# A change to a kernel

A Trainium2 kernel in Tile for eight cores. Each change is traced through the code before it is run; then its result is given, and at the end why.

## The inputs

From the reference program:

~~~python
D_MODEL = 1024
BATCH = 1
SEQ = 1024
DEPTH = 1
N_HEADS = 8
HEAD_DIM = 64
V_DIM = 2 * HEAD_DIM
ATTN_QK = N_HEADS * 2 * HEAD_DIM
ATTN_V = N_HEADS * V_DIM
Q_BLOCK = 128
POOL_WINDOWS = (2, 4, 8, 16)
N_POOL_GROUPS = len(POOL_WINDOWS)
POOL_GROUP_IN = 128
POOL_IN = N_POOL_GROUPS * POOL_GROUP_IN
POOL_GROUP_OUT = D_MODEL // N_POOL_GROUPS
N_BRANCHES = 2
IN_COLS = 2 * ATTN_QK + ATTN_V + POOL_IN + N_BRANCHES * D_MODEL
D_FF = -(-8 * D_MODEL // (3 * 256)) * 256
ALPHA = (2 * DEPTH) ** 0.25
BETA = (8 * DEPTH) ** -0.25
LN_EPS = 1e-5
RMS_EPS = 1e-5
N_MOD = 6
kernel_name = "hybrid_diffattn_multipool_deepnorm_block"
_first_inputs = setup_float32
_drawn_inputs = setup_float32
def setup_float32(seed: int = 0) -> dict:
    key = jax.random.key(0)
    ks = jax.random.split(key, 20)
    n = jax.random.normal
    f32 = jnp.float32
    L, D = DEPTH, D_MODEL
    return {
        "x": n(ks[0], (BATCH, SEQ, D), f32),
        "c": n(ks[1], (BATCH, D), f32),
        "w_ada": n(ks[2], (L, D, N_MOD * D), f32) * (0.5 * D ** -0.5),
        "b_ada": n(ks[3], (L, N_MOD * D), f32) * 0.01,
        "w_in": n(ks[4], (L, D, IN_COLS), f32) * D ** -0.5,
        "lambda_q1": n(ks[5], (L, HEAD_DIM), f32) * 0.1,
        "lambda_k1": n(ks[6], (L, HEAD_DIM), f32) * 0.1,
        "lambda_q2": n(ks[7], (L, HEAD_DIM), f32) * 0.1,
        "lambda_k2": n(ks[8], (L, HEAD_DIM), f32) * 0.1,
        "sub_g": 1.0 + 0.02 * n(ks[9], (L, V_DIM), f32),
        "w_pool": n(ks[10], (L, N_POOL_GROUPS, POOL_GROUP_IN, POOL_GROUP_OUT), f32) * POOL_GROUP_IN ** -0.5,
        "pool_scale": 1.0 + 0.1 * n(ks[11], (L, D), f32),
        "w_out": n(ks[12], (L, D, D), f32) * (BETA * D ** -0.5),
        "ln1_g": 1.0 + 0.02 * n(ks[13], (L, D), f32),
        "ln1_b": 0.02 * n(ks[14], (L, D), f32),
        "w_ffn_in": n(ks[15], (L, D, 2 * D_FF), f32) * D ** -0.5,
        "w_ffn_out": n(ks[16], (L, D_FF, D), f32) * (BETA * D_FF ** -0.5),
        "ln2_g": 1.0 + 0.02 * n(ks[17], (L, D), f32),
        "ln2_b": 0.02 * n(ks[18], (L, D), f32),
    }
def setup_float32(seed=0):
    import zlib
    import numpy as np
    out = dict(_first_inputs(seed))
    spreads = {}
    factors = {'b_ada': 8.0,
     'lambda_q1': 200.0,
     'lambda_k1': 8.0,
     'lambda_q2': 8.0,
     'lambda_k2': 8.0,
     'sub_g': 46.866,
     'pool_scale': 24.286,
     'ln1_g': 21.752,
     'ln1_b': 21.79,
     'ln2_g': 24.916,
     'ln2_b': 24.381,
     'w_ffn_in': 4.001,
     'w_ffn_out': 3.888}
    for name, (base, spread) in spreads.items():
        noise = np.random.default_rng([zlib.crc32(name.encode()), seed]).standard_normal(out[name].shape)
        drawn = base * np.exp(spread * noise) if base else spread * noise
        out[name] = __import__('jax').numpy.asarray(drawn.astype(out[name].dtype))
    for name, factor in factors.items():
        out[name] = (out[name] * factor).astype(out[name].dtype)
    return out
def setup_float32(seed=0):
    import zlib
    import numpy as np
    out = dict(_drawn_inputs(seed))
    spreads = {}
    factors = {'sub_g': 2.883, 'ln1_b': 2.696, 'ln2_g': 2.98, 'ln2_b': 2.963}
    for name, (base, spread) in spreads.items():
        noise = np.random.default_rng([zlib.crc32(name.encode()), seed]).standard_normal(out[name].shape)
        drawn = base * np.exp(spread * noise) if base else spread * noise
        out[name] = __import__('jax').numpy.asarray(drawn.astype(out[name].dtype))
    for name, factor in factors.items():
        out[name] = (out[name] * factor).astype(out[name].dtype)
    return out
def setup_inputs():
    return {k: jnp.asarray(v).astype(jnp.bfloat16) for k, v in setup_float32(0).items()}
~~~

## The kernel

This version passes the check below.

~~~python
import numpy as np
import ml_dtypes
import concourse.bass as bass
import concourse.tile as tile
from concourse import mybir
from concourse.libnrt import PhysicalAddress, get_dma_mask_from_physical, logical_to_physical_core_id
F32 = mybir.dt.float32
BF = mybir.dt.bfloat16
AF = mybir.ActivationFunctionType
OP = mybir.AluOpType
AX = mybir.AxisListType
ALPHA = 2.0 ** 0.25
GROUPS = [list(range(8))]
DFF = 2816
def input_shard_spec():
    all8 = ("core_a", "core_b", "hbm")
    return {
        "c": (None, all8),
        "w_ada": (None, all8, None),
        "w_pool": (None, ("core_a", "core_b"), None, "hbm"),
        "pool_scale": (None, all8),
    }
def _tables():
    bf = ml_dtypes.bfloat16
    ident = np.eye(128, dtype=np.float32).astype(bf)
    qaug = np.zeros((8, 24, 1024), np.float32)
    kaug = np.zeros((8, 24, 1024), np.float32)
    diag = np.zeros((8, 128, 128), np.float32)
    band = np.zeros((8, 128, 5 * 128), np.float32)
    loc = np.arange(128)
    t = np.arange(1024)
    for c in range(8):
        sl = 2.0 ** (-(c + 1))
        for i in range(8):
            cols = slice(128 * i, 128 * (i + 1))
            qaug[c, 3 * i, cols] = sl * loc
            qaug[c, 3 * i + 1, cols] = 1.0
            qaug[c, 3 * i + 2, cols] = 1.0
            for j in range(8):
                sg = float(np.sign(i - j))
                kc = slice(128 * j, 128 * (j + 1))
                kaug[c, 3 * i, kc] = -sg
                kaug[c, 3 * i + 1, kc] = -sl * 128 * abs(i - j)
                kaug[c, 3 * i + 2, kc] = sl * sg * loc
        diag[c] = -sl * np.abs(loc[:, None] - loc[None, :])
        half = (2, 4, 8, 16)[c // 2] // 2
        lo = np.clip(t - half, 0, 1024)
        hi = np.clip(t + half, 0, 1024)
        cnt = (hi - lo).astype(np.float32)
        full = ((t[:, None] >= lo[None, :]) & (t[:, None] < hi[None, :])).astype(np.float32)
        full -= np.diag(cnt)
        full *= 0.5 / cnt[None, :]
        for b, (j, i) in enumerate([(0, 1), (0, 0), (1, 1), (7, 7), (2, 1)]):
            band[c, :, b * 128:(b + 1) * 128] = full[j * 128:(j + 1) * 128, i * 128:(i + 1) * 128]
    return ident, qaug.astype(bf), kaug.astype(bf), diag.astype(bf), band.astype(bf)
def kernel(tc, ins, outs):
    nc = tc.nc
    V, S, T, G, SY = nc.vector, nc.scalar, nc.tensor, nc.gpsimd, nc.sync
    ds = bass.ds
    ident_np, qaug_np, kaug_np, diag_np, band_np = _tables()
    d_ident = nc.inline_tensor(ident_np, name="c_ident")
    d_identf = nc.inline_tensor(np.eye(128, dtype=np.float32), name="c_identf")
    d_qaug = nc.inline_tensor(qaug_np, name="c_qaug")
    d_kaug = nc.inline_tensor(kaug_np, name="c_kaug")
    d_diag = nc.inline_tensor(diag_np, name="c_diag")
    d_band = nc.inline_tensor(band_np, name="c_band")
    out = outs[0]
    x = ins["x"][0]
    E_ = mybir.EngineType
    KB = 1024
    from contextlib import ExitStack
    es = ExitStack()
    with es:
        P = es.enter_context(tc.tile_pool(name="P", bufs=1))
        big = es.enter_context(tc.tile_pool(name="big", bufs=2, space=bass.MemoryType.PSUM))
        sm = es.enter_context(tc.tile_pool(name="sm", bufs=1, space=bass.MemoryType.PSUM))
        D = es.enter_context(tc.tile_pool(name="D", bufs=1, space=bass.MemoryType.DRAM))
        es.enter_context(tc.manual_schedule(engines={E_.PE, E_.DVE, E_.Activation, E_.SP, E_.Pool}))
        def pbig():
            return big.tile([128, 1024], F32, name="pb", tag="pb")
        turn = [0]
        def psm(shape, dt=F32, slot=None):
            if slot is None:
                slot = turn[0] % 4
                turn[0] += 1
            return sm.tile(shape, dt, name=f"ps{slot}", tag=f"ps{slot}")
        blocks = [list(range(a, min(a + 4, 22))) for a in range(0, 22, 4)]
        w1 = [[P.tile([128, 8, 128 * len(b)], BF, name=f"w1_{j}_{g}") for g in range(2)] for j, b in enumerate(blocks)]
        ident = P.tile([128, 128], BF, name="ident")
        xo = P.tile([128, 1024], BF, name="xo")
        modc = P.tile([128, 48], F32, name="modc")
        g1b = P.tile([128, 1024], BF, name="g1b")
        rows = {n: P.tile([128, 1024], BF, name="row_" + n) for n in ("ln1_g", "ln1_b")}
        rv = P.tile([128, 8, 128], BF, name="rv")
        mhalf = P.tile([128, 8], F32, name="mhalf")
        moddr = D.tile([48, 128], BF, name="moddr")
        M_cm = tc.tile_pool(name="M", bufs=1)
        M = M_cm.__enter__()
        E_cm = tc.tile_pool(name="E", bufs=1, side="right")
        E = E_cm.__enter__()
        wada = E.tile([128, 6144], BF, name="wada", offset=0)
        hT = E.tile([128, 8, 1024], BF, name="hT", offset=16 * KB)
        win = [E.tile([128, 8, 128], BF, name=f"win{n}", offset=(32 + 2 * n) * KB) for n in range(3)]
        wug = E.tile([128, 8, 384], BF, name="wug", offset=38 * KB)
        hown = E.tile([128, 8, 128], BF, name="hown", offset=14 * KB)
        xown = E.tile([128, 1024], BF, name="xown", offset=12 * KB)
        wo = E.tile([128, 8, 1024], BF, name="wo", offset=44 * KB)
        cc = M.tile([128, 1], BF, name="cc")
        bad = M.tile([48, 128], BF, name="bad")
        identf = M.tile([128, 128], F32, name="identf")
        qA = M.tile([128, 1024], BF, name="qA")
        qB = M.tile([128, 1024], BF, name="qB")
        kA = M.tile([128, 1024], BF, name="kA")
        kB = M.tile([128, 1024], BF, name="kB")
        diag = M.tile([128, 128], BF, name="diag")
        band = M.tile([128, 640], BF, name="band")
        lamv = M.tile([128, 4, 64], BF, name="lamv")
        subg = M.tile([128, 128], BF, name="subg")
        wp = M.tile([128, 128], BF, name="wp")
        wps = M.tile([128, 128], BF, name="wps")
        psc = M.tile([128, 128], BF, name="psc")
        gsrc = M.tile([128, 16], F32, name="gsrc")
        gall = M.tile([128, 8, 16], F32, name="gall")
        gsrc2 = M.tile([128, 32], F32, name="gsrc2")
        gall2 = M.tile([128, 8, 32], F32, name="gall2")
        colm_cm = tc.collective(replica_groups=GROUPS, shared_outs=[gall[:], gall2[:], rv[:], hT[:]], sems=7)
        colm = colm_cm.__enter__()
        rs1, rs2, rs = colm.sems[0:3]
        wadav = ins["w_ada"][0]
        S.dma_start(out=cc[:], in_=ins["c"][0].rearrange("(p o) -> p o", o=1))
        for h in range(2):
            SY.dma_start(out=wada[:, h * 1024:(h + 1) * 1024], in_=wadav[:, h * 1024:(h + 1) * 1024])
        pid = SY.partition_id()
        pg = G.partition_id()
        SY.dma_start(out=xown[:], in_=x[ds(pid * 128, 128), :])
        S.dma_start(out=ident[:], in_=d_ident[:, :])
        S.dma_start(out=bad[:], in_=ins["b_ada"][0].rearrange("(j p) -> j p", p=128))
        win_v = ins["w_in"][0].rearrange("(k p) c -> p k c", p=128)
        offs = [pid * 128, pid * 128 + 1024, pid * 128 + 2048, (pid // 2) * 128 + 3072, pid * 128 + 3584, pid * 128 + 4608]
        def load_win(n):
            dst = win[n][:] if n < 3 else wug[:, :, (n - 3) * 128:(n - 2) * 128]
            return SY.dma_start(out=dst, in_=win_v[:, :, ds(offs[n], 128)])
        G.memset(mhalf[:], -0.5)
        eps1 = P.tile([128, 1], F32, name="eps1")
        V.memset(eps1[:], 1e-5)
        wz = M.tile([128, 512], BF, name="wz")
        V.memset(wz[:], 0.0)
        eps2 = P.tile([128, 1], F32, name="eps2")
        V.memset(eps2[:], 1e-5 / ALPHA ** 2)
        dum = P.tile([128, 1], F32, name="dum")
        S.activation(dum[:], eps1[:], AF.Tanh)
        for z in (kA, kB, qA, qB):
            V.memset(z[:], 0.0)
        def rsqrt(o, i, eps):
            V.tensor_scalar(o, i, eps, None, OP.add)
            return G.tensor_tensor(o, o, mhalf[:, 0:1], OP.pow)
        def root(o, i, eps):
            S.activation(o, i, AF.Sqrt, bias=eps)
        def act_table(func):
            S.activation(dum[:], eps1[:], func)
        def after(inst, dep):
            tc.add_manual_dep(inst.ins, dep.ins.name, mybir.DependencyInfo(
                mybir.DependencyClass.Sync, mybir.DependencyReason.DATA), reason="keep the DMA queue clear")
        def pidrow(src):
            return src[ds(pg, 1), :, :].rearrange("o r c -> (o r) c")
        G.dma_start(out=kA[64:88, :], in_=pidrow(d_kaug))
        G.dma_start(out=qA[64:88, :], in_=pidrow(d_qaug))
        G.dma_start(out=diag[:], in_=pidrow(d_diag))
        cf = M.tile([128, 1], F32, name="cf")
        ct = M.tile([128, 1], F32, name="ct")
        ca = M.tile([128, 1], BF, name="ca")
        V.tensor_copy(cf[:], cc[:])
        S.activation(ct[:], cf[:], AF.Tanh, scale=0.5)
        V.scalar_tensor_tensor(ct[:], ct[:], 1.0, cf[:], OP.add, OP.mult)
        V.tensor_scalar(ca[:], ct[:], 0.5, None, OP.mult)
        pb_ = psm([128, 48], BF)
        T.transpose(pb_[:], bad[:], ident[0:48, 0:48])
        pm = psm([128, 16])
        for j in range(16):
            T.matmul(pm[:, j:j + 1], wada[:, j * 128:(j + 1) * 128], ca[:], start=True, stop=True)
        gate = V.tensor_copy(gsrc[:], pm[:])
        after(load_win(1), gate)
        load_win(0)
        for n, k in enumerate(("lambda_q1", "lambda_k1", "lambda_q2", "lambda_k2")):
            SY.dma_start(out=lamv[:, n, :], in_=ins[k][0].partition_broadcast(128))
        inc1 = colm.remote_dma_broadcast_einops(gall[:], gsrc[:], remote_sem=rs1, repeat="R p f -> S p R f")
        colm.wait_inc(rs1, inc1, acquire=[gall[:]])
        st0 = M.tile([128, 2, 6], F32, name="st0")
        for h in range(2):
            V.bn_stats(st0[:, h, :], xown[:, h * 512:(h + 1) * 512])
        mv0 = M.tile([128, 2], F32, name="mv0")
        r0 = M.tile([128, 1], F32, name="r0")
        V.bn_aggr(mv0[:], st0[:].rearrange("p a b -> p (a b)"))
        rsqrt(r0[:], mv0[:, 1:2], 1e-5)
        pw = psm([128, 512])
        for n in range(8):
            T.matmul(pw[:], wz[:, 0:128], wz[:], start=True, stop=True)
        pown = [psm([128, 4, 128], BF) for _ in range(2)]
        badT = M.tile([128, 48], F32, name="badT")
        V.tensor_copy(badT[:], pb_[:])
        for n in (1, 4):
            V.tensor_scalar(badT[:, 8 * n:8 * n + 8], badT[:, 8 * n:8 * n + 8], 1.0, None, OP.add)
        for h in range(2):
            hs = slice(h * 512, (h + 1) * 512)
            V.tensor_scalar(xown[:, hs], xown[:, hs], mv0[:, 0:1], r0[:], OP.subtract, OP.mult)
            for k in range(4 * h, 4 * h + 4):
                T.transpose(pown[k % 2][:, k // 2, :], xown[:, k * 128:(k + 1) * 128], ident[:])
        V.tensor_reduce(modc[:, 0:16], gall[:].rearrange("p r j -> p j r"), AX.X, OP.add)
        V.tensor_tensor(modc[:, 0:16], modc[:, 0:16], badT[:, 0:16], OP.add)
        for n in range(10):
            T.matmul(pw[:], wz[:, 0:128], wz[:], start=True, stop=True)
        for n in range(4):
            k = 2 * n
            V.tensor_scalar(hown[:, k, :], pown[0][:, n, :], modc[:, 8 + k:9 + k], modc[:, k:k + 1], OP.mult, OP.add)
            S.activation(hown[:, k + 1, :], pown[1][:, n, :], AF.Identity, bias=modc[:, k + 1:k + 2], scale=modc[:, 9 + k:10 + k])
            inch = colm.remote_dma_broadcast_einops(
                hT[:, k:k + 2, :].rearrange("p k (r t) -> p k r t", r=8), hown[:, k:k + 2, :],
                remote_sem=colm.sems[3 + n], repeat="R p k t -> S p k R t")
            colm.wait_inc(colm.sems[3 + n], inch, acquire=[hT[:, k:k + 2, :]])
        pq0 = psm([128, 512], slot=2)
        pk = [pbig(), pbig()]
        first = None
        for n in range(4):
            for m in range(3):
                for k in (2 * n, 2 * n + 1):
                    rhs = hT[:, k, 512 * (m == 2):512 * (m == 2) + 512]
                    mm = T.matmul(pq0[:] if m == 0 else pk[m - 1][:, 0:512], win[min(m, 1)][:, k, :], rhs, start=(k == 0), stop=(k == 7))
                    if first is None:
                        first = mm
        after(load_win(2), first)
        for n in (3, 4, 5):
            load_win(n)
        G.dma_start(out=kB[0:24, :], in_=pidrow(d_kaug))
        G.dma_start(out=qB[0:24, :], in_=pidrow(d_qaug))
        G.dma_start(out=subg[:], in_=ins["sub_g"][0].partition_broadcast(128))
        G.dma_start(out=psc[:], in_=ins["pool_scale"][0].partition_broadcast(128))
        G.dma_start(out=wp[:], in_=ins["w_pool"][0].rearrange("o c e -> (o c) e"))
        G.dma_start(out=band[:], in_=pidrow(d_band))
        G.dma_start(out=identf[:], in_=d_identf[:, :])
        for h in range(2):
            SY.dma_start(out=wada[:, 2048 + h * 2048:4096 + h * 2048], in_=wadav[:, 2048 + h * 2048:4096 + h * 2048])
        SY.dma_start(out=xo[:], in_=x.rearrange("(p s) d -> p s d", s=8)[:, ds(pid, 1), :].rearrange("p o d -> p (o d)"))
        wov = ins["w_out"][0].rearrange("(k p) n -> p k n", p=128)
        for k in range(0, 8, 2):
            SY.dma_start(out=wo[:, k:k + 2, :], in_=wov[:, k:k + 2, :])
        for n in rows:
            SY.dma_start(out=rows[n][:], in_=ins[n][0].partition_broadcast(128))
        w1v = ins["w_ffn_in"][0].rearrange("(k p) c -> p k c", p=128)
        def load_w1(j, dep=None):
            a = blocks[j][0] * 128
            n = len(blocks[j]) * 128
            for g in range(2):
                for k in range(0, 8, 4):
                    ld = SY.dma_start(out=w1[j][g][:, k:k + 4, :], in_=w1v[:, k:k + 4, g * DFF + a:g * DFF + a + n])
                    if dep is not None:
                        after(ld, dep)
                        dep = None
        lp = M.tile([128, 2, 64], F32, name="lp")
        ls = M.tile([128, 2], F32, name="ls")
        nlam = M.tile([128, 1], F32, name="nlam")
        subh = M.tile([128, 128], BF, name="subh")
        V.tensor_tensor(lp[:, 0, :], lamv[:, 0, :], lamv[:, 1, :], OP.mult)
        V.tensor_tensor(lp[:, 1, :], lamv[:, 2, :], lamv[:, 3, :], OP.mult)
        V.tensor_reduce(ls[:], lp[:], AX.X, OP.add)
        S.activation(ls[:], ls[:], AF.Exp)
        V.tensor_tensor(nlam[:], ls[:, 1:2], ls[:, 0:1], OP.subtract)
        V.tensor_scalar(nlam[:], nlam[:], -0.2, None, OP.add)
        lo, hi = slice(0, 512), slice(512, 1024)
        S.activation(qA[0:64, lo], pq0[0:64, :], AF.Copy, scale=0.125)
        S.activation(kA[0:64, lo], pk[0][0:64, 0:512], AF.Copy)
        V.tensor_copy(kA[0:64, hi], pk[1][0:64, 0:512])
        S.activation(kB[64:128, lo], pk[0][64:128, 0:512], AF.Copy)
        V.tensor_copy(kB[64:128, hi], pk[1][64:128, 0:512])
        S.activation(qB[64:128, lo], pq0[64:128, :], AF.Copy, scale=0.125)
        def q_rest():
            pq1 = psm([128, 512], slot=0)
            for k in range(8):
                T.matmul(pq1[:], win[0][:, k, :], hT[:, k, hi], start=(k == 0), stop=(k == 7))
            S.activation(qA[0:64, hi], pq1[0:64, :], AF.Copy, scale=0.125)
            S.activation(qB[64:128, hi], pq1[64:128, :], AF.Copy, scale=0.125)
        vv = M.tile([128, 8, 128], BF, name="vv")
        uu = M.tile([128, 8, 128], BF, name="uu")
        th = M.tile([128, 8, 256], BF, name="th")
        sgA = M.tile([128, 8, 128], BF, name="sgA")
        pgt = M.tile([128, 8, 128], BF, name="pgt")
        pTs = M.tile([128, 8, 128], BF, name="pTs")
        def vproj(h):
            pv = psm([128, 4, 128], slot=1 + h)
            for j in range(4):
                t = 4 * h + j
                for k in range(8):
                    T.matmul(pv[:, j, :], hT[:, k, t * 128:(t + 1) * 128], win[2][:, k, :], start=(k == 0), stop=(k == 7))
            S.activation(vv[:, 4 * h:4 * h + 4, :], pv[:], AF.Copy)
        def small_prep():
            G.tensor_scalar(subh[:], subg[:], 0.4, None, OP.mult)
            G.tensor_tensor(wps[:], wp[:], psc[:], OP.mult)
        def mod_rest():
            pm2 = psm([128, 32], slot=1)
            for j in range(32):
                T.matmul(pm2[:, j:j + 1], wada[:, (16 + j) * 128:(17 + j) * 128], ca[:], start=True, stop=True)
            dep = S.activation(gsrc2[:], pm2[:], AF.Copy)
            inc2 = colm.remote_dma_broadcast_einops(gall2[:], gsrc2[:], remote_sem=rs2, repeat="R p f -> S p R f")
            colm.wait_inc(rs2, inc2, acquire=[gall2[:]])
            load_w1(0, dep)
            load_w1(1)
        def mod_cols():
            V.tensor_reduce(modc[:, 16:48], gall2[:].rearrange("p r j -> p j r"), AX.X, OP.add)
            V.tensor_tensor(modc[:, 16:48], modc[:, 16:48], badT[:, 16:48], OP.add)
            V.tensor_scalar(modc[:, 16:24], modc[:, 16:24], 1.0 / ALPHA, None, OP.mult)
            V.tensor_scalar(modc[:, 40:48], modc[:, 40:48], 0.5 / ALPHA, None, OP.mult)
        def mod_rows():
            pr_ = psm([48, 128], slot=0)
            T.matmul(pr_[:], modc[:], identf[:], start=True, stop=True)
            mrow = M.tile([48, 128], BF, name="mrow")
            V.tensor_copy(mrow[:], pr_[:])
            SY.dma_start(out=moddr[:], in_=mrow[:])
            SY.dma_start(out=g1b[:], in_=modf[2048:3072].partition_broadcast(128))
        def fold_g1(eng, k):
            eng.tensor_tensor(wo[:, k, 512:1024], wo[:, k, 512:1024], g1b[:, 512:1024], OP.mult)
        modf = moddr[:].rearrange("r f -> (r f)")
        A_cm = tc.tile_pool(name="A", bufs=2)
        A = A_cm.__enter__()
        RC = 128.0 ** -0.5
        st = {}
        def warm(slot=None):
            pw_ = pbig() if slot is None else psm([128, 512], slot=slot)
            T.matmul(pw_[:, 0:512], ident[:], hT[:, 0, 0:512], start=True, stop=True)
        def qkmm(i, m):
            q_, k_ = ((qA, kA), (qB, kB))[m]
            qs = slice(i * 128, (i + 1) * 128)
            ps = pbig()
            for h in range(2):
                isd = (i // 4 == h)
                T.matmul(ps[:, h * 512:(h + 1) * 512], q_[:, qs], k_[:, h * 512:(h + 1) * 512], start=True, stop=not isd)
                if isd:
                    T.matmul(ps[:, qs], ident[:], diag[:], start=False, stop=True)
            st[i, "ps", m] = ps
        def smax(i, m):
            if m == 0:
                st[i, "nm"] = A.tile([128, 2], F32, name="nm", bufs=3)
                st[i, "sm"] = A.tile([128, 2], F32, name="sums", bufs=3)
            V.tensor_reduce(st[i, "nm"][:, m:m + 1], st[i, "ps", m][:], AX.X, OP.max, negate=True)
        def sexp(i, m):
            pe = A.tile([128, 1024], BF, name=f"p{m}")
            S.activation(pe[:], st[i, "ps", m][:], AF.Exp, bias=st[i, "nm"][:, m:m + 1], accum_out=st[i, "sm"][:, m:m + 1])
            st[i, "p", m] = pe
        def sscale(i):
            s0 = st[i, "sm"][:, 0:1]
            es_ = A.tile([128, 1], F32, name="es_", bufs=4)
            sn = A.tile([128, 1], F32, name="sn", bufs=3)
            G.tensor_scalar(sn[:], s0, nlam[:], None, OP.mult)
            G.tensor_scalar(es_[:], s0, s0, 1e-5, OP.mult, OP.mult)
            st[i, "es"], st[i, "sn"] = es_, sn
        def ugp(i):
            pu = psm([128, 384], slot=0)
            for k in range(8):
                T.matmul(pu[:], hT[:, k, i * 128:(i + 1) * 128], wug[:, k, :], start=(k == 0), stop=(k == 7))
            st[i, "pu"] = pu
        def ugp_evac(i):
            pu = st[i, "pu"]
            S.activation(uu[:, i, :], pu[:, 0:128], AF.Copy)
            S.activation(th[:, i, :], pu[:, 128:384], AF.Tanh, scale=0.5)
            G.tensor_tensor(sgA[:, i, :], th[:, i, 0:128], subh[:], OP.mult)
            G.tensor_tensor(sgA[:, i, :], sgA[:, i, :], subh[:], OP.add)
        def coef(i):
            s_ = st[i, "sm"]
            cf_ = A.tile([128, 1], F32, name="cf_")
            V.reciprocal(cf_[:], s_[:, 1:2])
            st[i, "cf"] = cf_
        def comb(i):
            cf_ = st[i, "cf"]
            p0, p1 = st[i, "p", 0], st[i, "p", 1]
            V.tensor_scalar(p1[:], p1[:], st[i, "sn"][:], cf_[:], OP.mult, OP.mult)
            V.tensor_tensor(p0[:], p0[:], p1[:], OP.add)
        def atrans(i):
            aT = A.tile([128, 8, 128], BF, name="aT")
            st[i, "aT"] = aT
            pa = psm([128, 8, 128], BF, slot=2)
            for j in range(8):
                T.transpose(pa[:, j, :], st[i, "p", 0][:, j * 128:(j + 1) * 128], ident[:])
            S.activation(aT[:], pa[:], AF.Copy)
        def av(i):
            pop = psm([128, 256], slot=1 if i < 6 else 2)
            po = pop[:, 0:128]
            st[i, "p2"] = pop[:, 128:256]
            for j in range(8):
                T.matmul(po, st[i, "aT"][:, j, :], vv[:, j, :], start=(j == 0), stop=(j == 7))
            st[i, "po"] = po
        def half_big():
            return big.tile([128, 4, 128], BF, name="pb", tag="pb")
        def trans_half(src, dst, pa, h, eng):
            for j in range(4):
                T.transpose(pa[:, j, :], src[:, (4 * h + j) * 128:(4 * h + j + 1) * 128], ident[:])
            if eng is S:
                S.activation(dst[:, 4 * h:4 * h + 4, :], pa[:], AF.Copy)
            else:
                V.tensor_copy(dst[:, 4 * h:4 * h + 4, :], pa[:])
        def last_trans(m):
            aT = A.tile([128, 8, 128], BF, name="aT", tag=("aT", "p1")[m])
            st[7, "aT", m] = aT
            if m == 0:
                pa = big.tile([128, 8, 128], BF, name="pb", tag="pb")
                for j in range(8):
                    T.transpose(pa[:, j, :], st[7, "p", 0][:, j * 128:(j + 1) * 128], ident[:])
                V.tensor_copy(aT[:], pa[:])
            else:
                trans_half(st[7, "p", 1], aT, half_big(), 0, S)
                trans_half(st[7, "p", 1], aT, psm([128, 4, 128], BF, slot=3), 1, V)
        def last_av(m):
            if m == 0:
                st[7, "pop"] = psm([128, 384], slot=3)
                st[7, "p2"] = st[7, "pop"][:, 256:384]
            for j in range(8):
                T.matmul(st[7, "pop"][:, m * 128:(m + 1) * 128], st[7, "aT", m][:, j, :], vv[:, j, :], start=(j == 0), stop=(j == 7))
        def last_join():
            pop = st[7, "pop"]
            po = A.tile([128, 128], F32, name="po7", bufs=1)
            cs = A.tile([128, 1], F32, name="cs7", bufs=1)
            V.tensor_scalar(cs[:], st[7, "cf"][:], st[7, "sn"][:], None, OP.mult)
            V.tensor_copy(po[:], pop[:, 0:128])
            V.scalar_tensor_tensor(po[:], pop[:, 128:256], cs[:], po[:], OP.mult, OP.add)
            st[7, "po"] = po[:]
        def rms(i):
            po = st[i, "po"]
            sq = A.tile([128, 128], F32, name="sq")
            ss = A.tile([128, 1], F32, name="ss")
            S.activation(sq[:], po, AF.Square, scale=RC, accum_out=ss[:])
            if i < 6:
                G.tensor_scalar(ss[:], ss[:], st[i, "es"][:], None, OP.add)
                G.tensor_tensor(ss[:], ss[:], mhalf[:, 0:1], OP.pow)
            else:
                root(ss[:], ss[:], st[i, "es"][:])
            st[i, "ss"] = ss
        def pool1(*tiles):
            pp = psm([128, len(tiles), 128], slot=3 if len(tiles) == 1 else 0)
            for c, i in enumerate(tiles):
                srcs = [(i, 1 if i == 0 else (3 if i == 7 else 2))]
                if i > 0:
                    srcs.append((i - 1, 0))
                if i < 7:
                    srcs.append((i + 1, 4))
                for n, (j, b) in enumerate(srcs):
                    T.matmul(pp[:, c, :], uu[:, j, :], band[:, b * 128:(b + 1) * 128], start=(n == 0), stop=(n == len(srcs) - 1))
            S.activation(pTs[:, tiles[0]:tiles[-1] + 1, :], pp[:], AF.Copy)
        def pool2(i):
            T.matmul(st[i, "p2"], pTs[:, i, :], wps[:], start=True, stop=True)
        def gate_pool(i):
            p2 = st[i, "p2"]
            V.scalar_tensor_tensor(pgt[:, i, :], th[:, i, 128:256], 1.0, p2, OP.add, OP.mult)
        def premix(i):
            mx = A.tile([128, 128], F32, name="mx7")
            V.tensor_tensor(mx[:], st[i, "po"], sgA[:, i, :], OP.mult)
            gate_pool(i)
            st[i, "mx"] = mx
        tot = [0]
        def mix(i):
            mxb = A.tile([128, 128], BF, name="mxb", bufs=8)
            if i < 6:
                mx = A.tile([128, 128], BF, name="mx")
                V.scalar_tensor_tensor(mx[:], st[i, "po"], st[i, "ss"][:], sgA[:, i, :], OP.mult, OP.mult)
                G.tensor_tensor(mxb[:], mx[:], pgt[:, i, :], OP.add)
            else:
                V.reciprocal(st[i, "ss"][:], st[i, "ss"][:])
                V.scalar_tensor_tensor(mxb[:], st[i, "mx"][:], st[i, "ss"][:], pgt[:, i, :], OP.mult, OP.add)
            tot[0] += colm.remote_dma_broadcast_einops(
                rv[16 * i:16 * i + 16, :, :], mxb[:], remote_sem=rs, rearrange="R (b S) c -> S b R c")
        qkmm(0, 0)
        smax(0, 0)
        qkmm(0, 1)
        smax(0, 1)
        sexp(0, 0)
        sscale(0)
        vproj(0)
        qkmm(1, 0)
        sexp(0, 1)
        smax(1, 0)
        vproj(1)
        ugp(0)
        small_prep()
        ugp_evac(0)
        coef(0)
        for i in range(1, 7):
            qkmm(i, 1)
            sexp(i, 0)
            sscale(i)
            smax(i, 1)
            comb(i - 1)
            ugp(i)
            sexp(i, 1)
            if i >= 2:
                av(i - 2)
                pool2(i - 2)
                rms(i - 2)
            ugp_evac(i)
            qkmm(i + 1, 0)
            atrans(i - 1)
            smax(i + 1, 0)
            if i >= 2:
                gate_pool(i - 2)
                mix(i - 2)
            coef(i)
            pool1(i - 1)
            if i == 1:
                mod_rest()
            if i == 2:
                q_rest()
                mod_cols()
            if i == 3:
                load_w1(2)
                load_w1(3)
            if i == 4:
                mod_rows()
            if i == 6:
                V.tensor_scalar(rows["ln1_g"][:, 512:1024], rows["ln1_g"][:, 512:1024], -1.0, None, OP.mult)
        qkmm(7, 1)
        sexp(7, 0)
        sscale(7)
        smax(7, 1)
        av(5)
        pool2(5)
        rms(5)
        ugp(7)
        sexp(7, 1)
        ugp_evac(7)
        comb(6)
        last_trans(0)
        last_trans(1)
        pool1(6, 7)
        aT6 = A.tile([128, 8, 128], BF, name="aT")
        st[6, "aT"] = aT6
        trans_half(st[6, "p", 0], aT6, psm([128, 4, 128], BF, slot=2), 0, V)
        trans_half(st[6, "p", 0], aT6, half_big(), 1, S)
        act_table(AF.Sqrt)
        gate_pool(5)
        mix(5)
        coef(7)
        last_av(0)
        last_av(1)
        pool2(7)
        last_join()
        rms(7)
        premix(7)
        av(6)
        pool2(6)
        rms(6)
        mix(7)
        premix(6)
        mix(6)
        for n in range(10):
            warm()
        colm.wait_inc(rs, tot[0], acquire=[rv[:]])
        colm_cm.__exit__(None, None, None)
        A_cm.__exit__(None, None, None)
        M_cm.__exit__(None, None, None)
        F = es.enter_context(tc.tile_pool(name="F", bufs=1, reuse_waits="tile"))
        HS = [slice(0, 512), slice(512, 1024)]
        pr = psm([128, 4, 128], BF)
        pr2 = psm([128, 4, 128], BF)
        for j in range(8):
            T.transpose((pr, pr2)[j // 4][:, j % 4, :], rv[:, j, :], ident[:])
        mT = F.tile([128, 4, 128], BF, name="mT")
        mT2 = F.tile([128, 4, 128], BF, name="mT2")
        gate = V.tensor_copy(mT[:], pr[:])
        S.activation(mT2[:], pr2[:], AF.Copy)
        for k in range(8):
            fold_g1(V, k)
        g2b = F.tile([128, 1024], BF, name="g2b")
        after(SY.dma_start(out=g2b[:], in_=modf[5120:6144].partition_broadcast(128)), gate)
        for n in ("ln2_g", "ln2_b"):
            rows[n] = F.tile([128, 1024], BF, name="row_" + n)
            SY.dma_start(out=rows[n][:], in_=ins[n][0].partition_broadcast(128))
        w2 = [E.tile([128, 1024], BF, name=f"w2_{b}", offset=2 * b * KB) for b in range(22)]
        w2v = ins["w_ffn_out"][0].rearrange("(k p) n -> p k n", p=128)
        for j, blk in enumerate(blocks):
            for b in blk:
                SY.dma_start(out=w2[b][:], in_=w2v[:, b, :])
            if j + 4 < len(blocks):
                load_w1(j + 4)
        def warm2(n):
            for _ in range(n):
                pw_ = psm([128, 512])
                T.matmul(pw_[:], ident[:], mT_w[:], start=True, stop=True)
        def ln_begin(name, srcs):
            s6 = F.tile([128, 4, 6], F32, name="st" + name)
            c = 0
            mv = F.tile([128, 2], F32, name="mv" + name)
            r = F.tile([128, 1], F32, name="r" + name)
            for h in range(2):
                for src in srcs(h):
                    V.bn_stats(s6[:, c, :], src)
                    c += 1
            V.bn_aggr(mv[:], s6[:, 0:c, :].rearrange("p a b -> p (a b)"))
            return mv, r
        def wout(h):
            if h == 0:
                py = psm([128, 512])
                for k in range(8):
                    T.matmul(py[:], (mT, mT2)[k // 4][:, k % 4, :], wo[:, k, HS[0]], start=(k == 0), stop=(k == 7))
                V.tensor_tensor(t[:, HS[0]], py[:], g1b[:, HS[0]], OP.mult)
                V.tensor_tensor(t[:, HS[0]], t[:, HS[0]], xo[:, HS[0]], OP.add)
                return [t[:, 0:256], t[:, 256:512]]
            for n, q in enumerate(z1):
                cs = slice(512 + 256 * n, 768 + 256 * n)
                T.matmul(q, ident[:], xo[:, cs], start=True, stop=False)
                for k in range(8):
                    T.matmul(q, (mT, mT2)[k // 4][:, k % 4, :], wo[:, k, cs], start=False, stop=(k == 7))
            return z1
        def neg_centre(tl):
            for n in (0, 1):
                S.activation(nz[:, n * 256:(n + 1) * 256], tl[n], AF.Identity, bias=mv[:, 0:1], scale=-1.0)
        mT_w = wo[:, 0, 0:512]
        z1 = [pbig()[:, 0:256] for _ in range(2)]
        t = F.tile([128, 1024], BF, name="t")
        x1 = F.tile([128, 1024], BF, name="x1")
        nz = F.tile([128, 512], BF, name="nz")
        mv, r_ = ln_begin("z1", wout)
        root(r_[:], mv[:, 1:2], eps2[:])
        warm2(8)
        wz = F.tile([128, 128], BF, name="wz2")
        G.tensor_copy(wz[:], ident[:])
        neg_centre(z1)
        V.scalar_tensor_tensor(t[:, HS[0]], t[:, HS[0]], mv[:, 0:1], rows["ln1_g"][:, HS[0]], OP.subtract, OP.mult)
        V.reciprocal(r_[:], r_[:])
        V.tensor_tensor(t[:, HS[1]], nz[:], rows["ln1_g"][:, HS[1]], OP.mult)
        S.activation(t[:, HS[1]], t[:, HS[1]], AF.Copy, scale=r_[:])
        V.scalar_tensor_tensor(x1[:, HS[0]], t[:, HS[0]], r_[:], rows["ln1_b"][:, HS[0]], OP.mult, OP.add)
        def x1_half(h):
            if h == 1:
                V.tensor_tensor(x1[:, HS[1]], t[:, HS[1]], rows["ln1_b"][:, HS[1]], OP.add)
            return [x1[:, HS[h]]]
        for n in range(5):
            pw_ = psm([128, 512])
            T.matmul(pw_[:], wz[:], wo[:, 0, 0:512], start=True, stop=True)
        mv, r_ = ln_begin("x1", x1_half)
        for h in range(2):
            for n in range(4):
                pw_ = psm([128, 512])
                T.matmul(pw_[:], ident[:], x1[:, HS[h]], start=True, stop=True)
        root(r_[:], mv[:, 1:2], eps1[:])
        act_table(AF.Tanh)
        V.reciprocal(r_[:], r_[:])
        h2 = F.tile([128, 1024], BF, name="h2")
        ph = [psm([128, 4, 128], BF, slot=n) for n in range(2)]
        h2T = [F.tile([128, 4, 128], BF, name=f"h2T{n}") for n in range(2)]
        for h in range(2):
            V.tensor_scalar(h2[:, HS[h]], x1[:, HS[h]], mv[:, 0:1], r_[:], OP.subtract, OP.mult)
            for k in range(4 * h, 4 * h + 4):
                T.transpose(ph[h][:, k % 4, :], h2[:, k * 128:(k + 1) * 128], ident[:])
        for k in range(8):
            if k < 4:
                S.activation(h2T[0][:, k, :], ph[0][:, k, :], AF.Identity, bias=modc[:, 24 + k:25 + k], scale=modc[:, 32 + k:33 + k])
            else:
                V.tensor_scalar(h2T[1][:, k - 4, :], ph[1][:, k - 4, :], modc[:, 32 + k:33 + k], modc[:, 24 + k:25 + k], OP.mult, OP.add)
        KO = (0, 4, 1, 5, 2, 6, 3, 7)
        gath = E.tile([128, 8, 1024], BF, name="gath", offset=44 * KB)
        cg_cm = tc.collective(replica_groups=GROUPS, shared_outs=[gath[:]], sems=15)
        cg = cg_cm.__enter__()
        FT = es.enter_context(tc.tile_pool(name="FT", bufs=3))
        py0 = pbig()[:, 0:512]
        py1 = [psm([128, 256], slot=3)[:], pbig()[:, 0:256]]
        acts = {}
        def ffn1(j):
            blk = blocks[j]
            n = len(blk) * 128
            pgq = psm([128, 512], slot=(2 * j + 2) % 3)
            puq = psm([128, 512], slot=2 * j % 3)
            for g, dst in enumerate((pgq, puq)):
                for bi in range(len(blk)):
                    for k in KO:
                        T.matmul(dst[:, bi * 128:(bi + 1) * 128], w1[j][g][:, k, bi * 128:(bi + 1) * 128],
                                 h2T[k // 4][:, k % 4, :], start=(k == 0), stop=(k == 7))
            tht = FT.tile([128, 512], F32, name="tht")
            act = FT.tile([128, 512], BF, name="act")
            S.activation(tht[:, 0:n], pgq[:, 0:n], AF.Tanh, scale=0.5)
            V.scalar_tensor_tensor(tht[:, 0:n], tht[:, 0:n], 1.0, pgq[:, 0:n], OP.add, OP.mult)
            V.tensor_tensor(act[:, 0:n], tht[:, 0:n], puq[:, 0:n], OP.mult)
            acts[j] = act
        def ffn2(j, parts):
            for n in parts:
                q, cs = ((py0, HS[0]), (py1[0], slice(512, 768)), (py1[1], slice(768, 1024)))[n]
                for bi, b in enumerate(blocks[j]):
                    T.matmul(q, acts[j][:, bi * 128:(bi + 1) * 128], w2[b][:, cs], start=False, stop=(b == 21))
        def fold(j):
            for b in blocks[j]:
                V.tensor_tensor(w2[b][:], w2[b][:], g2b[:], OP.mult)
        T.matmul(py0, ident[:], x1[:, HS[0]], start=True, stop=False)
        for n, q in enumerate(py1):
            T.matmul(q, ident[:], x1[:, 512 + 256 * n:768 + 256 * n], start=True, stop=False)
        nb = len(blocks)
        for j in range(nb):
            fold(j)
            if j == 2:
                V.tensor_scalar(rows["ln2_g"][:, 512:1024], rows["ln2_g"][:, 512:1024], -1.0, None, OP.mult)
            ffn1(j)
            if 1 <= j < nb - 1:
                ffn2(j - 1, (0, 1, 2) if j < nb - 2 else (0,))
        for j, n in ((nb - 2, 0), (nb - 3, 1), (nb - 3, 2), (nb - 1, 0), (nb - 2, 1), (nb - 1, 1), (nb - 2, 2), (nb - 1, 2)):
            ffn2(j, (n,))
        act_table(AF.Sqrt)
        ob = F.tile([128, 1024], BF, name="ob")
        mv, r_ = ln_begin("z2", lambda h: py1 if h else [py0[:, 0:256], py0[:, 256:512]])
        root(r_[:], mv[:, 1:2], eps2[:])
        neg_centre(py1)
        PARTS = [slice(0, 256), slice(256, 512), slice(512, 1024)]
        for cs in PARTS:
            if cs.start < 512:
                V.scalar_tensor_tensor(t[:, cs], py0[:, cs], mv[:, 0:1], rows["ln2_g"][:, cs], OP.subtract, OP.mult)
            else:
                V.tensor_tensor(t[:, HS[1]], nz[:], rows["ln2_g"][:, HS[1]], OP.mult)
            if cs.start == 0:
                V.reciprocal(r_[:], r_[:])
            V.scalar_tensor_tensor(ob[:, cs], t[:, cs], r_[:], rows["ln2_b"][:, cs], OP.mult, OP.add)
        ov = out[0].rearrange("(p s) d -> p s d", s=8)
        for arm in tc.SwitchCoreId([E_.Pool, E_.SP]):
            rank = arm.logical % 8
            me = int(arm) % 128
            def phys(r):
                return logical_to_physical_core_id(arm.logical - rank + r, arm.node_id_4)
            root = phys(0)
            pa = PhysicalAddress.from_phys(root, node_id=arm.node_id_4)
            if rank:
                for n, cs in enumerate(PARTS):
                    cg.remote_dma(gath[:, rank, cs], ob[:, cs], remote_sem=cg.sems[2 * rank + n // 2 - 1], pid=pa.pnc, routing_id=pa.rid,
                                  dma_engine_mask=get_dma_mask_from_physical(me, root))
            else:
                cg.wait_entry_barrier(synchronizes=[gath[:]])
                for cs in PARTS[0:2]:
                    SY.dma_start(out=ov[:, 0, cs], in_=ob[:, cs])
                order = [(1, 2, 0), (0, 1, 1), (4, 6, 0), (2, 4, 0), (6, 8, 0), (1, 2, 1), (4, 6, 1), (2, 4, 1), (6, 8, 1)]
                for ra, rb, h in order:
                    for r in range(max(ra, 1), rb):
                        cg.wait_inc(cg.sems[2 * r + h - 1], (2 - h) * get_dma_mask_from_physical(phys(r), root).bit_count(),
                                    acquire=[gath[:, r, HS[h]]])
                    if ra:
                        SY.dma_start(out=ov[:, ra:rb, HS[h]], in_=gath[:, ra:rb, HS[h]])
                    else:
                        SY.dma_start(out=ov[:, 0, HS[h]], in_=ob[:, HS[h]])
        cg_cm.__exit__(None, None, None)
        E_cm.__exit__(None, None, None)
~~~

## The check

Each version is built for the chip and then run in the instruction-level simulator with its race detector on. The run must end, and the outputs must be finite and agree with the reference within bounds. A version can fail by a data race, a semaphore race, a deadlock, NaN or inf, wrong values, a read of memory that it has not written, or a refusal by the build. The simulator fills memory that was never written with NaN and refuses most reads of bytes that still belong to an earlier tile. Tile gives a tile its slot at its first write; tiles of one tag take their slots in the order in which the code first writes them, while other ready work may be reordered; a deadlock over slots is found when the kernel is built.

## Change 1, to the kernel above

~~~diff
--- before.py
+++ after.py
@@ -434,13 +434,13 @@
         def pool1(*tiles):
             pp = psm([128, len(tiles), 128], slot=3 if len(tiles) == 1 else 0)
             for c, i in enumerate(tiles):
-                srcs = [(i, 1 if i == 0 else (3 if i == 7 else 2))]
+                srcs = [(i, 1 if i == 0 else (3 if i == 7 else 2), 0, 128)]
                 if i > 0:
-                    srcs.append((i - 1, 0))
+                    srcs.append((i - 1, 0, 0, 8))
                 if i < 7:
-                    srcs.append((i + 1, 4))
-                for n, (j, b) in enumerate(srcs):
-                    T.matmul(pp[:, c, :], uu[:, j, :], band[:, b * 128:(b + 1) * 128], start=(n == 0), stop=(n == len(srcs) - 1))
+                    srcs.append((i + 1, 4, 120, 128))
+                for n, (j, b, ca_, cb_) in enumerate(srcs):
+                    T.matmul(pp[:, c, ca_:cb_], uu[:, j, :], band[:, b * 128 + ca_:b * 128 + cb_], start=(n == 0), stop=(n == len(srcs) - 1))
             S.activation(pTs[:, tiles[0]:tiles[-1] + 1, :], pp[:], AF.Copy)
         def pool2(i):
             T.matmul(st[i, "p2"], pTs[:, i, :], wps[:], start=True, stop=True)
@@ -554,14 +554,19 @@
         M_cm.__exit__(None, None, None)
         F = es.enter_context(tc.tile_pool(name="F", bufs=1, reuse_waits="tile"))
         HS = [slice(0, 512), slice(512, 1024)]
-        pr = psm([128, 4, 128], BF)
-        pr2 = psm([128, 4, 128], BF)
-        for j in range(8):
-            T.transpose((pr, pr2)[j // 4][:, j % 4, :], rv[:, j, :], ident[:])
-        mT = F.tile([128, 4, 128], BF, name="mT")
-        mT2 = F.tile([128, 4, 128], BF, name="mT2")
-        gate = V.tensor_copy(mT[:], pr[:])
-        S.activation(mT2[:], pr2[:], AF.Copy)
+        MP = ((0, 2, V), (2, 5, S), (5, 8, V))
+        mT = {}
+        gate = None
+        for n, (ka, kb, eng) in enumerate(MP):
+            pr = psm([128, 4, 128], BF, slot=n)
+            mt = F.tile([128, kb - ka, 128], BF, name=f"mT{n}")
+            for k in range(ka, kb):
+                T.transpose(pr[:, k - ka, :], rv[:, k, :], ident[:])
+                mT[k] = mt[:, k - ka, :]
+            if eng is S:
+                S.activation(mt[:], pr[:, 0:kb - ka, :], AF.Copy)
+            else:
+                gate = V.tensor_copy(mt[:], pr[:, 0:kb - ka, :])
         for k in range(8):
             fold_g1(V, k)
         g2b = F.tile([128, 1024], BF, name="g2b")
@@ -595,7 +600,7 @@
             if h == 0:
                 py = psm([128, 512])
                 for k in range(8):
-                    T.matmul(py[:], (mT, mT2)[k // 4][:, k % 4, :], wo[:, k, HS[0]], start=(k == 0), stop=(k == 7))
+                    T.matmul(py[:], mT[k], wo[:, k, HS[0]], start=(k == 0), stop=(k == 7))
                 V.tensor_tensor(t[:, HS[0]], py[:], g1b[:, HS[0]], OP.mult)
                 V.tensor_tensor(t[:, HS[0]], t[:, HS[0]], xo[:, HS[0]], OP.add)
                 return [t[:, 0:256], t[:, 256:512]]
@@ -603,7 +608,7 @@
                 cs = slice(512 + 256 * n, 768 + 256 * n)
                 T.matmul(q, ident[:], xo[:, cs], start=True, stop=False)
                 for k in range(8):
-                    T.matmul(q, (mT, mT2)[k // 4][:, k % 4, :], wo[:, k, cs], start=False, stop=(k == 7))
+                    T.matmul(q, mT[k], wo[:, k, cs], start=False, stop=(k == 7))
             return z1
         def neg_centre(tl):
             for n in (0, 1):
@@ -637,21 +642,28 @@
                 pw_ = psm([128, 512])
                 T.matmul(pw_[:], ident[:], x1[:, HS[h]], start=True, stop=True)
         root(r_[:], mv[:, 1:2], eps1[:])
-        act_table(AF.Tanh)
         V.reciprocal(r_[:], r_[:])
         h2 = F.tile([128, 1024], BF, name="h2")
-        ph = [psm([128, 4, 128], BF, slot=n) for n in range(2)]
-        h2T = [F.tile([128, 4, 128], BF, name=f"h2T{n}") for n in range(2)]
-        for h in range(2):
-            V.tensor_scalar(h2[:, HS[h]], x1[:, HS[h]], mv[:, 0:1], r_[:], OP.subtract, OP.mult)
-            for k in range(4 * h, 4 * h + 4):
-                T.transpose(ph[h][:, k % 4, :], h2[:, k * 128:(k + 1) * 128], ident[:])
-        for k in range(8):
-            if k < 4:
-                S.activation(h2T[0][:, k, :], ph[0][:, k, :], AF.Identity, bias=modc[:, 24 + k:25 + k], scale=modc[:, 32 + k:33 + k])
-            else:
-                V.tensor_scalar(h2T[1][:, k - 4, :], ph[1][:, k - 4, :], modc[:, 32 + k:33 + k], modc[:, 24 + k:25 + k], OP.mult, OP.add)
-        KO = (0, 4, 1, 5, 2, 6, 3, 7)
+        HP = ((0, 2, S), (2, 4, V), (4, 5, S), (5, 8, V))
+        h2T = {}
+        parts = []
+        for n, (ka, kb, eng) in enumerate(HP):
+            parts.append((psm([128, 4, 128], BF, slot=(n + 3) % 4), F.tile([128, kb - ka, 128], BF, name=f"h2T{n}")))
+            for k in range(ka, kb):
+                if k % 4 == 0:
+                    hs = HS[k // 4]
+                    V.tensor_scalar(h2[:, hs], x1[:, hs], mv[:, 0:1], r_[:], OP.subtract, OP.mult)
+                T.transpose(parts[n][0][:, k - ka, :], h2[:, k * 128:(k + 1) * 128], ident[:])
+                h2T[k] = parts[n][1][:, k - ka, :]
+        for n, (ka, kb, eng) in enumerate(HP):
+            for k in range(ka, kb):
+                src = parts[n][0][:, k - ka, :]
+                if eng is S:
+                    S.activation(h2T[k], src, AF.Identity, bias=modc[:, 24 + k:25 + k], scale=modc[:, 32 + k:33 + k])
+                else:
+                    V.tensor_scalar(h2T[k], src, modc[:, 32 + k:33 + k], modc[:, 24 + k:25 + k], OP.mult, OP.add)
+        act_table(AF.Tanh)
+        KO = (0, 2, 1, 3, 4, 5, 6, 7)
         gath = E.tile([128, 8, 1024], BF, name="gath", offset=44 * KB)
         cg_cm = tc.collective(replica_groups=GROUPS, shared_outs=[gath[:]], sems=15)
         cg = cg_cm.__enter__()
@@ -665,10 +677,12 @@
             pgq = psm([128, 512], slot=(2 * j + 2) % 3)
             puq = psm([128, 512], slot=2 * j % 3)
             for g, dst in enumerate((pgq, puq)):
-                for bi in range(len(blk)):
-                    for k in KO:
-                        T.matmul(dst[:, bi * 128:(bi + 1) * 128], w1[j][g][:, k, bi * 128:(bi + 1) * 128],
-                                 h2T[k // 4][:, k % 4, :], start=(k == 0), stop=(k == 7))
+                order = [(bi, k) for bi in range(len(blk)) for k in KO]
+                if j == 0 and g == 0:
+                    order = [(bi, k) for k in KO for bi in range(len(blk))]
+                for n, (bi, k) in enumerate(order):
+                    T.matmul(dst[:, bi * 128:(bi + 1) * 128], w1[j][g][:, k, bi * 128:(bi + 1) * 128],
+                             h2T[k], start=(n == 0 if j == 0 and g == 0 else k == 0), stop=(n == len(order) - 1 if j == 0 and g == 0 else k == 7))
             tht = FT.tile([128, 512], F32, name="tht")
             act = FT.tile([128, 512], BF, name="act")
             S.activation(tht[:, 0:n], pgq[:, 0:n], AF.Tanh, scale=0.5)
~~~

### Trace

1. The diff in order.
 - `pool1`: neighbour matmuls narrow to `pp[:, c, 0:8]` and `pp[:, c, 120:128]`, with matching `band` columns.
 - `rv` transposes: two turn-based `psm` tiles become three, slots 0, 1, 2; `mT` becomes a dict of slices of three F tiles `mT0..mT2`; `gate` is now the last V copy.
 - `wout`: `mT[k]` replaces the old pair, twice.
 - LN1 tail: `act_table(AF.Tanh)` moves down; four `psm` tiles (slots 3, 0, 1, 2) and four `h2T{n}` tiles replace two and two; `KO` is reordered.
 - `ffn1`: for `j == 0 and g == 0` the order is k outer, bi inner, with one start and one stop.

2. Are the dropped band columns zero? `half = (2,4,8,16)[c // 2] // 2` is at most 8, and `full[s, t]` is nonzero for `t - half <= s < t + half`. Band 0 is (j=0, i=1): s ≤ 127, t = 128 + a, so s ≥ 120 + a requires a ≤ 7. Columns 0..7 hold everything. Band 4 is (j=2, i=1): s ≥ 256 requires t + 8 > 256, so a ≥ 121; 120:128 covers it. The diagonal subtraction touches only blocks with j == i. Operand extents: `band[:, 512+120:640]` ends exactly at 640, and `pp` takes 8 columns in each case. The product loses nothing.

3. Does the narrow accumulation add correctly? For i=0 the list is (0, b1, 0..128), then (1, b4, 120..128) with stop. For i=3 it is the 128-column start, then 0..8, then 120..128. For i=7 it is (7, b3), then (6, b0, 0..8). The Trainium skill's PSUM page says a matmul without first_mm adds where the bit is set; the full-width start set all 128 columns. Columns 8..119 never see a stop flag, but that page states last_mm has no observable effect on hardware. In `pool1(6, 7)`, the start of c=1 clears the bank's bits, yet c=0 is already complete and only bits, not data, are cleared. Writer order is PE order; the S copy follows all of them. Closed.

4. The `psm` turn counter: `pb_`, `pm`, `pw` and two `pown` take turns 0..4, so turn is 5 at the tail. Formerly `pr` and `pr2` took 5 and 6; now they are explicit and `py` takes turn 5, slot 1. Who held these slots? Slot 0: `pool1(6, 7)`'s `pp`, read by S long before. Slot 1: `av(5)`'s `pop`, last read by `mix(5)` and `gate_pool(5)`. Slot 2: `av(6)`'s `pop`, read by `rms(6)`, `premix(6)`. All those readers are issued ahead of any engine's wait on the new transposes, so no cycle arises there.

5. `py` in slot 1 needs the n=1 `pr` released. Its sole reader is `S.activation(mt[:], pr[:, 0:kb - ka, :], AF.Copy)`, which waits only on PE transposes for k=2..4. Those precede `py`'s matmuls on PE. Next, `warm2(8)` takes turns 6..13: slots 2, 3, 0, 1 and round again. Slot 2 waits for V's copy into `mT2`, slot 3 for `last_join`'s reads, slot 0 for V's first copy, slot 1 at turn 9 for V's `tensor_tensor` on `py`. V reaches each without needing a later PE instruction. No loop of waits.

6. Are all `mT[k]` bytes written under that name? Ranges 0..2, 2..5, 5..8 give lengths 2, 3, 3 and index k - ka. Evacuation reads only `0:kb - ka`, the part transposed. F total is 8·256 = 2048 bytes per partition, as before. The names differ per n, so with `bufs=1` they do not share a slot. `gate` ends as the n=2 V copy, a real instruction, and the g2b DMA waits for it; that copy needs nothing from later SY work. Each transpose writes runs of 128 two-byte elements on a word boundary, the case the skill's PSUM page says lands in place.

7. The h2T section: HP covers 0..2, 2..4, 4..5, 5..8. At k=0 and k=4 the loop issues `V.tensor_scalar(h2[:, hs], ...)`, before the transposes that read each half. Slots are 3, 0, 1, 2, previously held by warm tiles with no reader. PE then holds 2, 2, 1, 3 transposes in separate banks. Evacuations: S takes k=0, 1, 4; V takes 2, 3, 5, 6, 7. Each reads one written slice with `modc` columns 24+k and 32+k, unchanged. PSUM sources with SBUF pointer scalars on S or V are legal. V's two h2 halves precede its evacuations, so V does not wait on a transpose that waits on V.

8. Does moving Tanh harm the Identity calls? They come before `act_table(AF.Tanh)`, with the sqrt set active. The skill's ScalarE page says cheap functions such as identity appear in every set, and a load precedes an activation that needs one. `dum` has no other reader. Closed.

9. Later slot users: `py1[0]` takes slot 3, held by part 0, which S alone reads. Its first write, the ident matmul, follows the transposes on PE. `ffn1(0)`: `pgq` slot 2 waits for V's k=5..7 reads, `puq` slot 0 for V's k=2, 3. Those V reads precede `fold(0)`. `ffn1(1)` uses slots 1 and 2; part 2 is read by S at k=4. Later j use only 0, 1, 2, leaving slot 3 to `py1[0]`. No cycle.

10. The riskiest place: `pgq` with one start. Trip n=0 is (bi=0, k=0), start=True: first_mm clears the bits of the whole 2 KiB bank on all four quadrants (M=128), then writes columns 0..127. Trips n=1..3, (1,0), (2,0), (3,0), start=False: do they add to the old transposes' bytes? Bits are clear there, so they overwrite and set. Trip n=4 is (0, k=2) and adds. The last, n=31, is (3, 7) with stop. This is the skill's first listed idiom for groups with disjoint columns in one bank. `pgq` is exactly 512 fp32, one bank, and no other start falls inside it. For other j or g, KO begins with 0 and ends with 7, so `k == 0` is first and `k == 7` last.

11. Names: `order` in `ffn1` is local; `ffn2`'s `parts` is its parameter; `hs`, `src`, `pr` have no later closure reader. `h2T[k]` is filled for all eight k before `ffn1`. No semaphore count changes.

12. Weighing: no fault followed from any place. The riskiest access is the start=False first write of `pgq` columns 128..511, closed by `start=(n == 0 ...)` clearing the whole bank beforehand. The forecast is a pass, with slight doubt left for a builder check on that form.

Verdict before the run: it passes the check (chance of passing: 90 in 100).

### Result

The version read memory that it had not written, or went out of bounds.

~~~text
concourse.bass_interp.WorkerFailure: Worker process crashed during simulation: 1 (exit code 1), 2 (exit code 1), 3 (exit code 1), 4 (exit code 1), 5 (exit code 1), 6 (exit code 1), 7 (exit code 1), 8 (exit code 1)
Worker 1 raised RuntimeError: Attempt to read data for sbuf tensor act_1440 (id: 219) accessed memory that's potentially conflicting with
- pgt_353 (line 285, id: 72)
(The other workers' errors are in this exception's `raised`, and on stderr.)
~~~

## Trying a fix

The message says that a read of an `act` tile met bytes that still belong to `pgt`, a tile of the closed pool `M` whose space `FT` reuses. `ffn1` sets `n = len(blk) * 128`, the width for `tht` and `act`. The new `for n, (bi, k) in enumerate(order):` rebinds it. A four-block `order` has 4 * 8 = 32 entries, so `n` leaves as 31 (15 for the last two-block group). The Tanh and both Vector operations then cover `0:31`, while `ffn2` reads 128 columns per block, so columns 31 and up were never written as `act`. Step 11 missed this name. The repair must keep the width alive through the loop. Renaming the counter does so at the fault and keeps the new order. The changed loops in `pool1`, `MP` and `HP` overwrite no value needed later.

~~~diff
--- before.py
+++ after.py
@@ -681,7 +681,7 @@
                 if j == 0 and g == 0:
                     order = [(bi, k) for k in KO for bi in range(len(blk))]
-                for n, (bi, k) in enumerate(order):
+                for pos, (bi, k) in enumerate(order):
                     T.matmul(dst[:, bi * 128:(bi + 1) * 128], w1[j][g][:, k, bi * 128:(bi + 1) * 128],
-                             h2T[k], start=(n == 0 if j == 0 and g == 0 else k == 0), stop=(n == len(order) - 1 if j == 0 and g == 0 else k == 7))
+                             h2T[k], start=(pos == 0 if j == 0 and g == 0 else k == 0), stop=(pos == len(order) - 1 if j == 0 and g == 0 else k == 7))
             tht = FT.tile([128, 512], F32, name="tht")
             act = FT.tile([128, 512], BF, name="act")
~~~

With `pos` as the counter, `n` stays 512, or 256 for the last group, so `tht` and `act` are written over every column that `ffn2` reads. No tile, slot or semaphore count changes. The new exposure is the read of `pgq` columns 31 to 511 for `j == 0`, which the first fault hid. Its single start clears the whole bank, and each block's first matmul then overwrites, so only a small doubt remains. Chance of passing: 93 in 100.

The patched version passed the check.

The passing run confirms that `n` must keep its width past the loop, and that the single start for `j == 0` and `g == 0` holds in the simulator; the patched version was not run on a chip. The patch cures the fault: `pos` only counts, and the later slices get 512 or 256 columns again. It adds no wait and gives up no part of the change. The printed code shows no other place to mend.

## Why change 1 failed

The deciding rules are Python's rebinding, which has no inner scope for a `for` target, and the check's refusal of bytes still owned by an earlier tile. Before the change, the matmul loops in `ffn1` bound only `g`, `dst`, `bi` and `k`, so the width outlived them. A chip would be harmed too (not run): nothing else fills the missing columns, so stale bytes become matmul weights and enter the output sums.

The trace in hindsight. Step 11 went wrong. It checked `order`, `parts`, `hs`, `src` and `pr` for name clashes but not `n`, which has later readers in the same function.

Step 10 had the decisive number in hand, "The last, n=31", but followed `n` only through `start=` and `stop=`. Carrying it on to `S.activation(tht[:, 0:n], pgq[:, 0:n], AF.Tanh, scale=0.5)` and the `act[:, 0:n]` write, then comparing with the 128-column reads in `ffn2`, would have shown the gap before the run.

Step 12 therefore named the wrong riskiest place. The single-start accumulation in `pgq` stays in the patched version, which passes. Step 5 is also incomplete: it lets slot 3 wait only for `last_join`'s reads, but `gate_pool(7)`, called later in `premix(7)`, reads that tile through `p2`. That read is also V's and needs no later PE instruction, so step 5's conclusion stands.

To carry over. When an edit adds a loop variable to a function, search that function for the same name set earlier and read later, and carry the loop's final value into every later slice bound, as with `n` in `ffn1`.
